# A change to a kernel

A Trainium2 kernel in raw Bass. Each change is traced through the code before it is run; then its result is given, and at the end why.

## The inputs

From the reference program:

~~~python
D_MODEL = 2048
BATCH = 1
SEQ = 256
DEPTH = 1
ATTN_WIDTH = D_MODEL // 2
ATTN_HEAD_DIM = 128
N_ATTN_HEADS = ATTN_WIDTH // ATTN_HEAD_DIM
SSM_WIDTH = D_MODEL - ATTN_WIDTH
SSM_HEAD_DIM = 64
N_SSM_HEADS = SSM_WIDTH // SSM_HEAD_DIM
N_SSM_GROUPS = 2
SSM_HEADS_PER_GROUP = N_SSM_HEADS // N_SSM_GROUPS
D_STATE = 128
SSM_CONV = 4
SSM_CHUNK = 256
SSM_CONV_CH = SSM_WIDTH + 2 * N_SSM_GROUPS * D_STATE
MOBA_BLOCK = 256
MOBA_TOPK = 3
MOBA_Q_CHUNK = 32
REL_BUCKETS = 32
REL_MAX_DIST = 128
FFN_DIM = 5632
FFN_CONV = 3
IN_COLS = 3 * ATTN_WIDTH + 2 * SSM_WIDTH + 2 * N_SSM_GROUPS * D_STATE + N_SSM_HEADS
EPS = 1e-6
GRID_W = 64
MEM_LEN = 256
NA_HEADS = 8
NA_HEAD_DIM = 128
NA_WIDTH = NA_HEADS * NA_HEAD_DIM
NA_ROWS_MAX = 8
NA_COLS = 16
MLA_HEADS = 8
MLA_Q_RANK = 512
MLA_KV_RANK = 256
MLA_NOPE_DIM = 128
MLA_ROPE_DIM = 64
MLA_V_DIM = 128
MLA_QK_DIM = MLA_NOPE_DIM + MLA_ROPE_DIM
MLA_WIDTH = MLA_HEADS * MLA_V_DIM
ROPE_THETA = 10000.0
Q_BLOCK = 128
X_HEADS = 4
def setup_inputs(seed=0):
    out = dict(first_inputs(seed))
    for name, value in second_inputs(seed + 1).items():
        if name != "x":
            out[name + "_2"] = value
    return out
def setup_inputs(seed=0):
    import zlib
    import numpy as np
    out = dict(_drawn_inputs(seed))
    spreads = {}
    factors = {'norm_mix_g': 2.761,
     'conv_ssm_b': 8.0,
     'd_skip': 4.111,
     'ssm_norm_g': 3.47,
     'norm_ffn_g': 3.278,
     'conv_ffn_b': 8.0,
     'ln_mix_2': 2.926,
     'q_norm_2': 8.0,
     'kv_norm_2': 4.916,
     'na_out_norm_2': 5.122,
     'mla_out_norm_2': 5.479,
     'ln_mem_2': 8.0,
     'mem_norm_2': 8.0,
     'ln_ffn_2': 5.037,
     'final_norm_2': 2.789}
    for name, (base, spread) in spreads.items():
        noise = np.random.default_rng([zlib.crc32(name.encode()), seed]).standard_normal(out[name].shape)
        drawn = base * np.exp(spread * noise) if base else spread * noise
        out[name] = __import__('jax').numpy.asarray(drawn.astype(out[name].dtype))
    for name, factor in factors.items():
        out[name] = (out[name] * factor).astype(out[name].dtype)
    return out
~~~

## The kernel

This version passes the check below. Parts that the changes do not touch are left out, as marked.

~~~python
from contextlib import ExitStack
import numpy as np
import concourse.bass as bass
from concourse import mybir
F32 = mybir.dt.float32
F32R = mybir.dt.float32r
I32 = mybir.dt.int32
ALU = mybir.AluOpType
ACT = mybir.ActivationFunctionType
AX_X = mybir.AxisListType.X
P = 128
D = 2048
S = 256
FF = 5632
FC = FF // P
EPS = 1e-6
MASKED = -3.0e38
TILE = 2048
HALF = TILE // 2
RAW = 4
SLOTS = 4
# ... lines 22 to 35 left out
H0 = {k: 2 * v for k, v in T0.items()}
# ... lines 37 to 39 left out
G0, _g = {}, 0
for _name, _n in GROUPS:
    G0[_name] = _g
    _g += _n
ADA_ORDER = [1, 0, 2, 4, 3, 5]
ADA_PSUM = 7
# ... lines 46 to 84 left out
def moba_at(u):
    return AL0["moba"] + u if u < 2 else AL0["moba2"] + u - 2
def tmp_before(name):
    return TMP0[name]
K0 = {"mem": 0, "mix": 4, "ffn": 8, "lnmix": 12, "qkv": 20, "lnmem": 22, "lnffn": 26}
NORM = {_n: _i + 1 for _i, _n in enumerate(["mem", "mix", "mixs", "moba", "ffn", "lnmix", "qkv", "na", "mla",
# ... lines 91 to 95 left out
           11: ["rot", H0["ukv"]], **{_i: [H0["ukv"] + _i - 11] for _i in range(12, 18)},
           18: [H0["wa2"] + 3], 19: [H0["wa2"] + 4], 20: [H0["wa2"] + 5, H0["wa2"] + 6],
           **{_i: [H0["wa2"] + _i - 14] for _i in range(21, 32)}}
def ssm_until(h):
    return H0["qkv"] + 6 + 26 * h // 16
def moba_until(i):
    if i < 8:
# ... lines 103 to 109 stand in the diff
            return n0 + (n1 - n0) * (h - a) // (b - a)
def block_program(nc, stream, ada, xT, memT, vecs, consts, onehot, relb, rpb_dram, fin_row, out, rel_small,
                  rel_dram, k_dram, v_dram):
    ctx = ExitStack()
    with ctx:
        def sb(name, shape, dt=F32):
            return ctx.enter_context(nc.sbuf_tensor(name, shape, dt))
        def sem(name):
            return ctx.enter_context(nc.semaphore(name))
        raw = sb("raw", [P, RAW, TILE])
        w_hi = sb("w_hi", [P, SLOTS, HALF], F32R)
        w_lo = sb("w_lo", [P, SLOTS, HALF], F32R)
        res = sb("res", [P, 16, S])
        a_both = sb("a_both", [P, 16, 2, S], F32R)
        a_hi, a_lo = a_both[:, :, 0, :], a_both[:, :, 1, :]
# ... lines 125 to 130 left out
        mod = sb("mod", [P, 6, 16])
        small = sb("small", [P, 64])
# ... lines 133 to 139 left out
        ada_acc = arena[:, 11264:13312]
# ... lines 141 to 151 left out
        bias = work[:, 0:1024].rearrange("p (r n) -> p r n", r=2)
# ... lines 153 to 159 left out
        ps = ctx.enter_context(nc.psum_tensor("ps", [P, 8, 512], F32))
# ... lines 161 to 166 left out
        row_a, row_b, row_c = rstd[:, 0:S], rstd[:, S:2 * S], rstd[:, 2 * S:3 * S]
# ... lines 168 to 189 left out
        def ffn_pair(p):
            return work[:, 2048 + p % 4 * 512:2560 + p % 4 * 512].rearrange("p (c t) -> p c t", t=S)
        def early(k):
            return arena[:, 10240 + k * S:10240 + (k + 1) * S]
        def ada_part(p):
            return ps[:, 4 + 2 * p:6 + 2 * p, :].rearrange("p b n -> p (b n)")
# ... lines 196 to 203 left out
        half_used = sem("half_used")
        evac = [sem("evac0"), sem("evac1")]
# ... lines 206 to 208 left out
        dve_step = sem("dve_step")
        fold_ready, dts_ready, zsq_ready = sem("fold_ready"), sem("dts_ready"), sem("zsq_ready")
        tmp_ready, ah_ready, al_ready = sem("tmp_ready"), sem("ah_ready"), sem("al_ready")
# ... lines 212 to 228 left out
            sem("seg_ready"), sem("seg_summed"), sem("decay_ready"), sem("m_ready"),
            sem("y_ready"), sem("y_done"))
        rot_ready, rot_done = sem("rot_ready"), sem("rot_done")
        out_ready, out_scaled, s_out = sem("out_ready"), sem("out_scaled"), sem("s_out")
        s_gain, rt_ready, rt_copied = sem("s_gain"), sem("rt_ready"), sem("rt_copied")
        last_y, fsq_ready, fin_ready = sem("last_y"), sem("fsq_ready"), sem("fin_ready")
        sq2_ready, sq2_done = sem("sq2_ready"), sem("sq2_done")
# ... lines 236 to 241 stand in the diff
        fg_ready, hsq_ready, gs_ready = sem("fg_ready"), sem("hsq_ready"), sem("gs_ready")
        def col(name, i=0, n=1):
            return vec[:, V0[name] + i:V0[name] + i + n]
        def const(name, a=0, b=None):
            width = dict(CONST)[name]
            return con[:, C0[name] + a:C0[name] + (width if b is None else b)]
        def acc(G):
            return ps[:, 2 * (G % 2):2 * (G % 2) + 2, :].rearrange("p b (c t) -> p (b c) t", t=S)
# ... lines 250 to 257 left out
        def ada_slot(n):
            at = ADA_AT[n] - 15360
            return arena[:, ADA_AT[n]:ADA_AT[n] + 1024] if at < 0 else work[:, 3072 + at:4096 + at]
        def head_out(u, chunks):
            if chunks == 1:
                return ps[:, 6 + u % 2:7 + u % 2, 0:S]
            return acc(u)[:, 0:chunks, :]
# ... lines 265 to 270 left out
        def _(sp):
            def stream_tile(t, first=False, i=None, step=4):
                if not first:
                    sp.wait_ge(lo_ready, 2 * t - 2 * RAW + 2 if i is None else i * 2 * step + (2 * t - 2 * RAW + 2))
                sp.dma_start(raw[:, t % RAW], stream[t if i is None else i * step + t])\
                  .then_inc(raw_landed[t % RAW], 16)
            def ada_row(n):
                if ADA_LAST[n] is not None:
                    sp.wait_ge(ada_used, ADA_LAST[n] + 1)
                if n == ADA_Z:
                    sp.wait_ge(sq2_done, 4)
                if ADA_AT[n] == 10240 and n < ADA_Q + 4:
                    sp.wait_ge(gram_ready, 2)
                if ADA_AT[n] == 15360 and n < ADA_Q + 4:
                    sp.wait_ge(al_ready, al_before("mix") + 4)
                if n == ADA_X:
                    sp.wait_ge(r_ready, NORM["mixs"])
                sp.dma_start(ada_slot(n), ada[n]).then_inc(ada_landed[ADA_SEM[n]], 16)
# ... lines 289 to 303 left out
            for t in range(4, T0["up"]):
# ... lines 305 to 309 left out
                if 14 <= t < 18:
                    q = t - 14
                    sp.dma_start(res[:, 4 * q:4 * q + 4, :], xT[:, 4 * q:4 * q + 4, :]).then_inc(s_res[q], 16)
# ... lines 313 to 321 left out
            with sp.Fori(0, 8) as g:
                for s in range(8):
                    stream_tile(101 + s, i=g, step=8)
                    if s % 2 == 0:
                        n = g * 4 + (160 + s // 2)
                        sp.wait_ge(ada_used, n - 1)
                        sp.dma_start(ada_slot(160 + s // 2 % 2), ada[n]).then_inc(ada_landed[s // 2 % 2], 16)
# ... lines 329 to 355 left out
        def _(pool):
            pool.memset(ones[:, :], 1.0).then_inc(ones_ready, 1)
            def low_part(h, i=None):
                pool.wait_ge(hi_ready, h + 1 if i is None else i * 8 + (h + 1))
                pool.tensor_tensor(w_lo[:, h % SLOTS], raw_half(h), w_hi[:, h % SLOTS].bitcast(F32),
                                   ALU.subtract).then_inc(lo_ready, 1)
# ... lines 362 to 367 left out
        def _(act):
# ... lines 369 to 380 left out
            def his(base, n, h=None):
                for i in range(n):
                    hi(h, base + i)
# ... lines 384 to 408 left out
            def exp_head(u):
                act.wait_ge(max_ready, u + 1)
                src = logit[:, u % 2, :] if u < 16 else ps[:, 4 + u % 2, :]
                for qt in range(2):
                    ins = act.activation(prob[:, u % 2, qt * S:(qt + 1) * S], src[:, qt * S:(qt + 1) * S],
                                         ACT.Exp, bias=small[:, 4 * (u % 2) + qt:4 * (u % 2) + qt + 1],
                                         scale=1.0 if u < 16 else 192 ** -0.5,
# ... lines 416 to 451 left out
            def mix_operand(q):
# ... lines 453 to 455 left out
                for j in range(4):
                    c = 4 * q + j
                    ins = act.activation(t[:, j, :], t[:, j, :], ACT.Identity, bias=mod[:, 1, c:c + 1],
                                         scale=mod[:, 0, c:c + 1])
# ... lines 460 to 528 left out
            for j in range(2):
# ... lines 530 to 533 left out
                act.activation(z_r[:, 4 * j:4 * j + 4, :], acc(G), ACT.Silu).then_inc(evac[G % 2], 1)
# ... lines 535 to 538 left out
            def qkv_out(g):
# ... lines 540 to 543 left out
                if g < 4:
                    act.copy(region(0, 16)[:, 4 * g:4 * g + 4, :], acc(G)).then_inc(evac[G % 2], 1)
# ... lines 546 to 548 left out
            def mixs_high(q):
                act.wait_ge(y_scaled, q + 1)
                act.wait_ge(half_used, hq + 46 + 2 * q)
                act.copy(a_hi[:, 8 + 4 * q:12 + 4 * q, :], z_r[:, 4 * q:4 * q + 4, :]).then_inc(ah_ready, 1)
# ... lines 553 to 604 left out
            beside(moba_until(15), H0["wa"])
# ... lines 606 to 609 left out
                    else:
                        G = G0[name] + q
                        act.wait_ge(evac[G % 2], G // 2 + 1)
                return wait
            ha, hu = H0["wa"], H0["up"]
            his(ha + 3, 1)
            for q in range(3):
# ... lines 617 to 636 stand in the diff
                act.activation(conv[:, par, 0:2, :], conv[:, par, 0:2, :], ACT.Silu).then_inc(silu_ready, 1)
            def hidden_high(name, n):
                if name == "down":
                    act.wait_ge(hid_ready, min(2 * n + 2, 22))
                elif n <= 10:
                    for G in (G0["gu"] + 2 * n, G0["gu"] + 2 * n + 1):
                        act.wait_ge(evac[G % 2], G // 2 + 1)
                act.wait_ge(half_used, H0[name] + (2 * n - 6 if n < 2 else 4 * (n - 1)))
                quad, a = n % 11, (n % 2) * 4
                act.copy(a_hi[:, a:a + 4, :], hidden[:, 4 * quad:4 * quad + 4, :]).then_inc(hs_ready, 1)
# ... lines 647 to 657 left out
            def second_sums(name, g, i=None):
                halves = H0[name] + 8 * g + 8
                act.wait_ge(half_used, halves if i is None else i * 16 + halves)
                taken = g - 1 if name == "up" else 22 + g - 3
                if taken > 0:
                    act.wait_ge(two_added, taken if i is None else i * 2 + taken)
# ... lines 664 to 679 left out
            def with_gain(name, q, gain):
                if q >= 2:
                    act.wait_ge(al_ready, al_before(name) + q - 1)
                k = tmp_before(name) + q
                gained(tmp_of(k), res[:, 4 * q:4 * q + 4, :], gain).then_inc(tmp_ready, 1)
# ... lines 685 to 723 left out
            act.wait_ge(sq2_done, K0["qkv"] + 2)
# ... lines 725 to 731 left out
            def side(i):
                if i == 2:
                    act.wait_ge(tmp_ready, t_qkv + 1)
                    act.wait_ge(half_used, hw2 + 58)
                    act.copy(a_hi[:, 8:12, :], ckv_r[:, 0:4, :]).then_inc(ah_ready, 1)
                if i == 3:
                    act.wait_ge(tmp_ready, t_qkv + 2)
                    act.wait_ge(half_used, hw2 + 59)
                    act.copy(a_hi[:, 12:14, :], ckv_r[:, 4:6, :]).then_inc(ah_ready, 1)
                if i in (14, 15):
# ... lines 742 to 746 left out
                    for t in range(2):
                        ins = act.activation(v2_r[:, t, 512 * j:512 * j + 512], acc_tok(G)[:, t, :], ACT.Copy,
                                             scale=tok(1, t))
# ... lines 750 to 793 left out
            def exp_x(u):
                act.wait_ge(max_ready, u + 1)
                for qt in range(2):
                    ins = act.activation(prob[:, u % 2, qt * S:(qt + 1) * S], ps[:, 4, qt * S:(qt + 1) * S],
                                         ACT.Exp, bias=small[:, 4 * (u % 2) + qt:4 * (u % 2) + qt + 1],
                                         scale=512 ** -0.5,
# ... lines 800 to 804 left out
            def xo_high(q, src):
                act.wait_ge(half_used, hx + 26 + 2 * q)
                act.copy(a_hi[:, 4 * q:4 * q + 4, :], src).then_inc(ah_ready, 1)
# ... lines 808 to 850 left out
            def gate_silu(par, g, i=None):
                act.wait_ge(gs_ready, g + 1 if i is None else i * 2 + (g + 1))
# ... lines 853 to 904 left out
            for q in range(2):
                for t in range(2):
                    y = res_tok(q)[:, t, :]
                    act.activation(y, y, ACT.Copy, scale=fin_y[:, t:t + 1]).then_inc(out_scaled, 1)
        @block.tensor
        def _(pe):
            def wait_half(h, i=None, step=0):
                pe.wait_ge(lo_ready, h + 1 if i is None else i * step + (h + 1))
            def half_T(h, out4, c0, first, last, chunks=4, inc=True):
                for k in range(2):
                    for f in range(chunks):
                        w = slice(k * 512 + f * P, k * 512 + (f + 1) * P)
                        o = out4[:, f, :]
                        pe.matmul(o, w_hi[:, h % SLOTS, w], a_hi[:, c0 + k, :], start=first and k == 0 and f % 2 == 0,
                                  stop=False, skip_group_check=True)
                        pe.matmul(o, w_hi[:, h % SLOTS, w], a_lo[:, c0 + k, :], start=False, stop=False,
                                  skip_group_check=True)
# ... lines 922 to 929 stand in the diff
                        pe.matmul(o, w_hi[:, h % SLOTS, w], a_both[:, c0 + k], start=first and k == 0,
                                  stop=False, skip_group_check=True)
                        mm = pe.matmul(o[:, 0, :], w_lo[:, h % SLOTS, w], a_hi[:, c0 + k, :], start=False,
                                       stop=last and k == 1, skip_group_check=True)
                mm.then_inc(half_used, 1)
            def group_two(name, g, i=None):
                G, h0 = G0[name] + g, H0[name] + 8 * g
                n = G // 2
                pe.wait_ge(evac[G % 2], n if i is None else i + n)
                for s in range(8):
                    wait_half(h0 + s, i, 16)
                    half_two(h0 + s, g, 2 * s, s == 0, s == 7)
            def half_N(h, out2, c0, first, last, width=512):
                for k in range(2):
                    for t in range(2):
                        w = slice(k * 512, k * 512 + width)
                        a = slice(t * P, (t + 1) * P)
                        pe.matmul(out2[:, t, 0:width], a_hi[:, c0 + k, a], w_hi[:, h % SLOTS, w],
                                  start=first and k == 0, stop=False, skip_group_check=True)
                        pe.matmul(out2[:, t, 0:width], a_lo[:, c0 + k, a], w_hi[:, h % SLOTS, w],
                                  start=False, stop=False, skip_group_check=True)
                        mm = pe.matmul(out2[:, t, 0:width], a_hi[:, c0 + k, a], w_lo[:, h % SLOTS, w],
                                       start=False, stop=last and k == 1, skip_group_check=True)
                mm.then_inc(half_used, 1)
            def al_quad(k):
                pe.wait_ge(al_ready, k)
            def group(kind, G, h0, al=None, i=None, chunks=4):
                n = G // 2
                pe.wait_ge(evac[G % 2], n if i is None else i + n) if (i is not None or n) else None
# ... lines 959 to 991 left out
            def ada_sum(s, bank=7, at=0):
                pe.wait_ge(fold_ready, 2 * s + 2)
                if s:
                    pe.wait_ge(mod_ready, s)
                blocks = folded[:, s % 2, :].rearrange("p (c r) -> p r c", r=4)
                for r in range(4):
                    mm = pe.matmul(ps[32 * r:32 * r + 32, bank, at:at + 16], const("fold"), blocks[:, r, :],
                                   start=True, stop=True, skip_group_check=True)
                mm.then_inc(ada_summed, 1)
            def row_sums(name, *sums_):
                pe.wait_ge(r_ready, NORM[name])
                for o, parts in sums_:
                    for k, r in enumerate(parts):
                        mm = pe.matmul(o, ones[:, :], r, start=k == 0, stop=k == len(parts) - 1,
                                       skip_group_check=True)
                mm.then_inc(r_summed, 1)
            def transposed(src, o):
                for t in range(2):
                    mm = pe.transpose(o[:, t * P:(t + 1) * P], src[:, t * P:(t + 1) * P], ident)
                mm.then_inc(tok_ps, 1)
# ... lines 1012 to 1041 left out
            for k in range(16):
# ... lines 1043 to 1045 left out
                mm = pe.matmul(o, w_lo[:, h % SLOTS, w], a_hi[:, k, :], start=False, stop=k == 15,
                               skip_group_check=True)
            mm.then_inc(half_used, 2)
            def turn_steps():
                pe.wait_ge(dt_copied, 1)
                for t in range(2):
                    mm = pe.transpose(acc_tok(G0["dt"])[:, 1, 16 * t:16 * t + 16], dt_row[:, t * P:(t + 1) * P],
# ... lines 1053 to 1071 left out
            pe.wait_ge(fold_ready, ADA_PSUM)
            for t in range(2):
                for hf in range(2):
                    for c in range(4):
                        mm = pe.transpose(ps[:, 4 + 2 * t + hf, c * P:(c + 1) * P],
                                          xs_r[:, 4 * hf + c, t * P:(t + 1) * P], ident)
                    mm.then_inc(xt_ready, 1)
# ... lines 1079 to 1081 left out
            for g in range(2):
                pe.matmul(ps[:, 4 + g, 0:S], bc_r[:, g, 0:P], bc_r[:, 2 + g, :], start=True, stop=True,
                          skip_group_check=True)
                pe.matmul(ps[:, 4 + g, S:S + P], bc_r[:, g, P:S], bc_r[:, 2 + g, P:S], start=True,
                          stop=True, skip_group_check=True).then_inc(gram_ready, 1)
            tri, after = const("tri"), const("after")
            def segment(h):
# ... lines 1089 to 1096 left out
                pe.matmul(o[:, P:S], ones[:, :], r[:, S:S + P], start=False, stop=True,
                          skip_group_check=True)
                pe.matmul(o[:, S:S + P], after, r[:, S:S + P], start=True, stop=True,
                          skip_group_check=True).then_inc(seg_summed, 1)
            def state_out(h):
# ... lines 1102 to 1111 left out
                pe.matmul(o[:, P:S], xtok(1, h * 64, 64), m[:, S:S + P], start=False, stop=True,
                          skip_group_check=True).then_inc(y_ready, 1)
# ... lines 1114 to 1128 left out
            def scores(u):
# ... lines 1130 to 1136 left out
                for qt in range(2):
                    o = ps[:, 4 + u % 2, qt * S:(qt + 1) * S]
                    a = slice(qt * P, (qt + 1) * P)
                    if u < 16:
                        mm = pe.matmul(o, q_r[:, h, a], k_r[:, h, :], start=True, stop=True, skip_group_check=True)
                    else:
                        lo = 64 * (h % 2)
                        pe.matmul(o, qn_r[:, h, a], kn_r[:, h, :], start=True, stop=False, skip_group_check=True)
                        mm = pe.matmul(o, ckv_r[lo:lo + 64, h // 2, a], ckv_r[lo:lo + 64, 6, :], start=False,
                                       stop=True, skip_group_check=True)
                mm.then_inc(s_ready, 1)
            def bank_free(u):
                if u >= 2:
                    pe.wait_ge(al_ready, moba_at(u - 2) + 1 if u < 10 else al_before("na") + u - 9)
            def turn(u):
# ... lines 1152 to 1155 left out
                for kt in range(2):
                    for qt in range(2):
                        mm = pe.transpose(ps[:, 6 + u % 2, kt * S + qt * P:kt * S + (qt + 1) * P],
                                          prob[:, u % 2, qt * S + kt * P:qt * S + (kt + 1) * P], ident)
                mm.then_inc(pt_ready, 1)
            def values(u):
# ... lines 1162 to 1167 left out
                for kt in range(2):
                    mm = pe.matmul(o, v[:, kt, h * P:(h + 1) * P], probT[:, u % 2, kt * S:(kt + 1) * S],
                                   start=kt == 0, stop=kt == 1, skip_group_check=True)
                mm.then_inc(o_ready, 1)
# ... lines 1172 to 1181 left out
                beside(moba_until(2 * u - 1), moba_until(2 * u))
                turn(u)
                beside(moba_until(2 * u), moba_until(2 * u + 1))
                if u:
                    values(u - 1)
            values(7)
            beside(moba_until(15), moba_until(15) + 3)
# ... lines 1189 to 1198 stand in the diff
                pe.matmul(ps[:, 4, 0:S], ones[:, :], early(k), start=k == 0, stop=False, skip_group_check=True)
            for p in range(2):
                if p:
                    pe.wait_ge(sq2_ready, K0["ffn"] + 4)
                else:
                    pe.wait_ge(last_sq, 1)
                for j in range(2 * p, 2 * p + 2):
# ... lines 1206 to 1216 stand in the diff
                    group_two("up", g, i)
            group_two("up", 20)
            for s in range(8):
                wait_half(H0["up"] + 168 + s)
                if s == 0:
                    G = G0["up"] + 21
                    pe.wait_ge(evac[G % 2], G // 2)
                if s == 6:
                    G = G0["up"] + 20
                    pe.wait_ge(evac[G % 2], G // 2 + 1)
                    ada_sum(5, 0)
                half_two(H0["up"] + 168 + s, 21, 2 * s, s == 0, s == 7)
            def down(name, hs0):
# ... lines 1230 to 1232 left out
                def step(half, n, i, first, last):
                    par = n % 2
                    base_n = base + 4 * n
                    pe.wait_ge(hl_ready, hs0 + n + 1 if i is None else i * 2 + (hs0 + n + 1))
                    for s in range(4):
                        cg, kp = s // 2, s % 2
                        if first and kp == 0 and half == 0:
                            pe.wait_ge(evac[sets[cg]], (G + cg) // 2)
                        if first and s == 0 and half == 0 and name == "down":
# ... lines 1242 to 1258 left out
            def win2_half(n):
# ... lines 1260 to 1266 left out
                c0 = (2 * s + 8) % 16
# ... lines 1268 to 1271 left out
            def rotate(name, G, chunks):
                pe.wait_ge(evac[G % 2], G // 2)
                for j, c in enumerate(chunks):
                    mm = pe.matmul(acc(G)[:, j, :], const("rot"), ckv_r[:, c, :], start=True, stop=True,
                                   skip_group_check=True)
                mm.then_inc(rot_ready, 1)
# ... lines 1278 to 1369 left out
            def scores_x(u):
# ... lines 1371 to 1374 left out
                for qt in range(2):
                    for c in range(4):
                        mm = pe.matmul(ps[:, 4, qt * S:(qt + 1) * S], qx_r[:, 4 * x + c, qt * P:(qt + 1) * P],
                                       kx_r[:, 4 * x + c, :], start=c == 0, stop=c == 3, skip_group_check=True)
                mm.then_inc(s_ready, 1)
            def turn_x(u):
                pe.wait_ge(p_ready, u + 1)
                pe.wait_ge(pt_copied, u)
                for kt in range(2):
                    for qt in range(2):
                        mm = pe.transpose(ps[:, 5, kt * S + qt * P:kt * S + (qt + 1) * P],
                                          prob[:, u % 2, qt * S + kt * P:qt * S + (kt + 1) * P], ident)
                mm.then_inc(pt_ready, 1)
            def values_x(u):
# ... lines 1389 to 1392 left out
                if x == 3:
                    pe.wait_ge(al_ready, al_before("xo") + 3)
                for c in range(4):
                    for kt in range(2):
                        w = slice((4 * x + c) * P, (4 * x + c + 1) * P)
                        mm = pe.matmul(x_out()[:, c, :], vx_r[:, kt, w], probT[:, u % 2, kt * S:(kt + 1) * S],
                                       start=kt == 0, stop=kt == 1, skip_group_check=True)
                mm.then_inc(o_ready, 1)
# ... lines 1401 to 1426 left out
            def turn_residual(q):
                if q >= 2:
                    pe.wait_ge(rt_copied, q - 1)
                for t in range(2):
                    for j in range(4):
                        mm = pe.transpose(turned_quad(q)[:, t, j * P:(j + 1) * P],
                                          res[:, 4 * q + j, t * P:(t + 1) * P], ident)
                mm.then_inc(rt_ready, 1)
# ... lines 1435 to 1452 left out
        def _(dve):
            linked = [0]
            def link(ins):
                linked[0] += 1
                ins.then_inc(dve_step, 1)
            def settle(extra=None):
                dve.wait_ge(dve_step, linked[0] if extra is None else extra + linked[0])
            def chunked(ap):
                return ap.rearrange("p (c t) -> p c t", t=S)
            def ada_row(n):
                hs, k, p = n // 16, n % 16, n // 16 % 2
# ... lines 1464 to 1476 stand in the diff
                    dve.wait_ge(ada_used, n + 1)
                    fold_half(hs, a)
            def fold_half(hs, sums):
                s, p = hs // 2, hs % 2
                at = 13312 if hs >= 10 else 12288 if hs == 8 else 11264
                t = arena[:, at:at + 1024]
                dve.wait_ge(fold_ready, hs) if hs else None
                link(dve.transpose(t, sums))
                settle()
                if s >= 2:
                    dve.wait_ge(ada_summed, s - 1)
                dve.tensor_reduce(folded[:, s % 2, 32 * p:32 * p + 32], t.rearrange("p (b i) -> p b i", i=32), AX_X,
                                  ALU.add).then_inc(fold_ready, 1)
            rows_done = [0]
            def ada_rows(until):
                for n in range(rows_done[0], until):
                    ada_row(n)
                rows_done[0] = max(rows_done[0], until)
            def ada_mod(s, bank=7, at=0):
                dve.wait_ge(ada_summed, s + 1)
                sl = ADA_ORDER[s]
                dve.tensor_tensor(mod[:, s, :], ps[:, bank, at:at + 16], col("b_ada", 16 * sl, 16), ALU.add)\
                   .then_inc(mod_ready, 1)
                dve.wait_ge(mod_ready, s + 1)
                if sl in (1, 4):
                    g = col("mix_g" if sl == 1 else "ffn_g", 0, 16)
                    dve.scalar_tensor_tensor(out=mod[:, s, :], in0=mod[:, s, :], scalar=1.0, in1=g,
                                             op0=ALU.add, op1=ALU.mult).then_inc(mod_scaled, 1)
                    dve.wait_ge(mod_scaled, 1 if sl == 1 else 2)
            def root(v, u, y):
                link(dve.tensor_scalar(u.bitcast(I32), v.bitcast(I32), 1, None, ALU.logical_shift_right))
                settle()
                link(dve.tensor_scalar(y.bitcast(I32), u.bitcast(I32), -1.0, float(0x5F3759DF), ALU.mult,
                                       ALU.add))
                settle()
                for _ in range(3):
                    link(dve.scalar_tensor_tensor(out=u, in0=v, scalar=-0.5, in1=y, op0=ALU.mult,
                                                  op1=ALU.mult))
                    settle()
                    link(dve.tensor_tensor(u, u, y, ALU.mult))
                    settle()
                    link(dve.scalar_tensor_tensor(out=y, in0=u, scalar=1.5, in1=y, op0=ALU.add,
                                                  op1=ALU.mult))
                    settle()
            def means(name, *sums_):
                dve.wait_ge(r_summed, NORM[name])
                for v, width in sums_:
                    link(dve.tensor_scalar(v, v, 1.0 / width, EPS, ALU.mult, ALU.add))
                settle()
            def add_up(k, dst, n=4):
                dve.wait_ge(sq2_ready, k + 1)
                dve.tensor_reduce(dst, sq2(k, n).rearrange("p c t -> p t c"), AX_X, ALU.add).then_inc(sq2_done, 1)
            def parts_ready(k):
                dve.wait_ge(sq2_done, k + 1)
                dve.engine_nop().then_inc(r_ready, 1)
            def low(name, q, at, src):
                dve.wait_ge(ah_ready, al_before(name) + q + 1)
                dve.tensor_tensor(a_lo[:, at:at + 4, :], src, a_hi[:, at:at + 4, :].bitcast(F32),
                                  ALU.subtract).then_inc(al_ready, 1)
# ... lines 1536 to 1539 left out
            def token_scaled(name, q, n):
                if q >= 2:
                    dve.wait_ge(al_ready, al_before(name) + q - 1)
                dve.tensor_tensor(tmp_of(tmp_before(name) + q), res_quad(q), over_chunks(row_a, 4), ALU.mult)\
                   .then_inc(xr_ready, 1)
            def out_rows(dst, G, row, halves, n=4):
                dve.wait_ge(half_used, halves)
                dve.tensor_tensor(dst, acc(G)[:, 0:n, :], over_chunks(row, n), ALU.mult).then_inc(evac[G % 2], 1)
# ... lines 1548 to 1582 left out
            def head_low(u, at, gain, n):
                dve.wait_ge(ah_ready, n)
                dve.scalar_tensor_tensor(out=a_lo[:, at, :], in0=ps[:, 6 + u % 2, 0:S], scalar=gain,
                                         in1=a_hi[:, at, :].bitcast(F32), op0=ALU.mult, op1=ALU.subtract)\
                   .then_inc(al_ready, 1)
            def heads_sum(n, src, dst):
                dve.wait_ge(hsq_ready, n)
                dve.tensor_reduce(dst, src.rearrange("p c t -> p t c"), AX_X, ALU.add).then_inc(r_ready, 1)
            def residual(q, src, halves, signal, gate=None):
                dve.wait_ge(half_used, halves)
                r = res[:, 4 * q:4 * q + 4, :]
                if gate is None:
                    ins = dve.tensor_tensor(r, src, r, ALU.add)
                else:
                    for j in range(4):
                        ins = dve.scalar_tensor_tensor(out=r[:, j, :], in0=src[:, j, :],
# ... lines 1599 to 1601 left out
            def hidden_low(hs0, n):
                dve.wait_ge(hs_ready, hs0 + n + 1)
                quad, a = n % 11, (n % 2) * 4
                dve.tensor_tensor(a_lo[:, a:a + 4, :], hidden[:, 4 * quad:4 * quad + 4, :],
                                  a_hi[:, a:a + 4, :].bitcast(F32), ALU.subtract).then_inc(hl_ready, 1)
# ... lines 1607 to 1616 left out
            def convolve(dst, src, w, b, taps, signal, extra=None):
                for c in range(4):
                    link(dve.tensor_scalar(dst[:, c, :], src[:, c, :], w(c, taps - 1), b(c), ALU.mult,
                                           ALU.add))
                for shift in range(1, taps):
                    settle(extra)
                    for c in range(4):
                        ins = dve.scalar_tensor_tensor(out=dst[:, c, shift:S], in0=src[:, c, 0:S - shift],
                                                       scalar=w(c, taps - 1 - shift),
                                                       in1=dst[:, c, shift:S], op0=ALU.mult, op1=ALU.add)
                        if shift < taps - 1:
                            link(ins)
                ins.then_inc(signal, 1)
            def conv_ssm(name, g, j, par):
                G = G0[name] + g
                dve.wait_ge(half_used, H0[name] + 8 * g + 8)
                if j == 2:
                    dve.wait_ge(silu_ready, 1)
                convolve(conv[:, par], acc(G), lambda c, t: col("cs_w", 4 * (4 * j + c) + t),
                         lambda c: col("cs_b", 4 * j + c), 4, evac[G % 2])
# ... lines 1637 to 1642 stand in the diff
            for q in range(4):
                low_of_ring("mem", q, 4 * q)
            add_up(0, early(0))
            add_up(1, early(1))
            ada_rows(2)
            dve.wait_ge(rel_ps, 1)
            settle()
# ... lines 1650 to 1653 left out
            ada_rows(4)
            v, u = ps[:, 7, 0:S], ps[:, 7, S:2 * S]
            means("mem", (v, D))
            root(v, u, row_c)
            dve.engine_nop().then_inc(row_ready, 1)
            def boundary(s):
                if s == 0:
                    means("mix", (ps[:, 6, 0:S], D))
                    root(ps[:, 6, 0:S], ps[:, 6, S:2 * S], row_a)
                    ada_rows(46)
                ada_mod(s)
# ... lines 1665 to 1694 left out
            hx, hb, hq, hw, ha = H0["xs"], H0["bz"], H0["qkv"], H0["wb"], H0["wa"]
# ... lines 1696 to 1703 left out
            dve.wait_ge(half_used, H0["dt"] + 2)
# ... lines 1705 to 1707 left out
            for t in range(2):
                ins = dve.tensor_tensor(dts[:, 0, 16 * t:16 * t + 16], acc_tok(G)[:, 1, 16 * t:16 * t + 16],
# ... lines 1710 to 1740 left out
            for t in range(2):
                ins = dve.scalar_tensor_tensor(out=dts[:, 11, 16 * t:16 * t + 16],
# ... lines 1743 to 1749 left out
            for g in range(2):
                dve.tensor_tensor(gram[:, g, 0:S], ps[:, 4 + g, 0:S], tri, ALU.mult)
                ins = dve.tensor_tensor(gram[:, g, S:S + P], ps[:, 4 + g, S:S + P], tri[:, 0:P], ALU.mult)
            ins.then_inc(gram_masked, 1)
            dve.wait_ge(gram_masked, 1)
            def mixing(h):
# ... lines 1756 to 1758 left out
                for t, (a, b) in enumerate([(0, S), (S, S + P)]):
                    ins = dve.scalar_tensor_tensor(out=mix_m[:, h % 2, a:b], in0=ps[:, 6 + h % 2, a:b],
# ... lines 1761 to 1783 left out
            dve.engine_nop().then_inc(r_ready, 1)
# ... lines 1785 to 1788 left out
            for c in range(8):
                g = c // 4
                ins = dve.scalar_tensor_tensor(out=z_r[:, c, :], in0=z_r[:, c, :], scalar=col("ssm_g", c),
# ... lines 1792 to 1794 left out
            def moba_low(u):
                head_low(u, u, col("attn_g", u), moba_at(u) + 1)
            def mixs_low(q):
                low("mixs", q, 8 + 4 * q, z_r[:, 4 * q:4 * q + 4, :])
            def residual_part(name, q, gate):
                G = G0[name] + q
                residual(q, acc(G), H0[name] + 4 * q + 4, evac[G % 2], gate)
            front(0)
            back(0)
            for u in range(8):
# ... lines 1805 to 1809 left out
                if u == 5:
                    residual_part("wb", 0, 2)
                if u == 7:
                    residual_part("wb", 1, 2)
                rows_to(moba_until(2 * u))
                if u == 3:
                    mixs_low(1)
# ... lines 1817 to 1824 stand in the diff
            dve.engine_nop().then_inc(row_ready, 1)
            residual_part("wb", 3, 2)
# ... lines 1827 to 1833 stand in the diff
                                                   in1=row_b, op0=ALU.mult, op1=ALU.mult)
                link(ins)
                settle()
                return dve.tensor_tensor(res_quad(q)[:, a:b, :], acc(G)[:, a:b, :], res_quad(q)[:, a:b, :], ALU.add)
            for q in range(3):
                G = G0["wa"] + q
                wa_out(q, 0, 4).then_inc(evac[G % 2], 1)
                rows_to(ha + 4 * q + 4)
                if q:
                    add_up(K0["ffn"] + q - 1, early(q - 1))
            add_up(K0["ffn"] + 2, early(2))
# ... lines 1845 to 1880 stand in the diff
                dve.tensor_tensor(o, o, low_sums(g), ALU.add).then_inc(two_added, 1)
                dve.wait_ge(two_added, n + 1 if i is None else i * 2 + (n + 1))
            def up_conv(g, i=None, extra=None):
                G = G0["up"] + g
                both_sums(g, g, i)
                if g >= 2:
                    dve.wait_ge(hid_ready, g - 1 if i is None else i * 2 + (g - 1))
                def column(name, n, k):
                    if i is None:
# ... lines 1890 to 1893 left out
            def up_gate(g, i=None):
                base = 3 + g + 1
                dve.wait_ge(silu_ready, base if i is None else i * 2 + base)
                o = hidden[:, 2 * g:2 * g + 2, :] if i is None else hidden[:, bass.ds(i * 4 + 2 * g, 2), :]
                dve.tensor_tensor(o, conv[:, g % 2, 0:2, :], conv[:, g % 2, 2:4, :], ALU.mult)\
                   .then_inc(hid_ready, 1)
            def last_slice_rows(i):
                for s in range(4):
# ... lines 1902 to 1904 left out
                    a = ada_acc[:, s % 2 * 1024:(s % 2 + 1) * 1024]
                    dve.scalar_tensor_tensor(out=a, in0=ada_slot(160 + s % 2),
                                             scalar=small[:, bass.ds(i * 2 + (16 + s // 2), 1)], in1=a,
                                             op0=ALU.mult, op1=ALU.add).then_inc(ada_used, 1)
            dve.wait_ge(fold_ready, 10)
            link(dve.memset(ada_acc, 0.0))
            hu = H0["up"]
# ... lines 1912 to 1937 left out
            def residual_row(q, src, halves, signal, count, row):
                dve.wait_ge(half_used, halves)
# ... lines 1940 to 1942 left out
                dve.tensor_tensor(res_quad(q), res_quad(q), t, ALU.add).then_inc(signal, 1)
# ... lines 1944 to 1953 left out
            def gated_out(q, halves, signal):
                dve.wait_ge(half_used, halves)
                for a in range(2):
                    if a:
                        settle()
                    for j in range(4):
                        r = res[:, 4 * q + j, :]
                        ins = dve.scalar_tensor_tensor(out=r, in0=acc_two(q)[:, j, a, :],
# ... lines 1962 to 1982 left out
            dve.tensor_tensor(row_a, row_b, row_c, ALU.mult).then_inc(row_ready, 1)
# ... lines 1984 to 1987 left out
            for q in range(4):
                ins = dve.tensor_tensor(res_quad(q), res_quad(q), over_chunks(row_c, 4), ALU.mult)
# ... lines 1990 to 2164 left out
            def token_out(q, halves, signal):
                o = acc_tok(G0["down2"] + q) if q < 2 else ps[:, 2 * q:2 * q + 2, :]
                dve.wait_ge(half_used, halves)
                for t in range(2):
                    y = res_tok(q)[:, t, :]
                    ins = dve.scalar_tensor_tensor(out=y, in0=o[:, t, :], scalar=tok(0, t), in1=y, op0=ALU.mult,
# ... lines 2171 to 2205 left out
    both = np.stack([gate.reshape(k, -1, 256), value.reshape(k, -1, 256)], axis=2)
# ... lines 2207 to 2212 left out
    after = (p[:, None] > p[None, :]).astype(np.float32)
# ... lines 2214 to 2240 left out
def _layout(a):
# ... lines 2242 to 2252 left out
    up = a["w_up"][0]
# ... lines 2254 to 2300 left out
~~~

## The check

Each version is built for the chip and then run in the instruction-level simulator with its race detector on. The run must end, and the outputs must be finite and agree with the reference within bounds. A version can fail by a data race, a semaphore race, a deadlock, NaN or inf, wrong values, a read of memory that it has not written, or a refusal by the build. The simulator fills memory that was never written with NaN and refuses most reads of bytes that still belong to an earlier tile.

## Change 1, to the kernel above

~~~diff
--- before.py
+++ after.py
@@ -103,7 +103,8 @@
         return H0["qkv"] + 40 + i + 1
     return H0["wb"] + 12 * (i - 7) // 8
 ROW_POINTS = [(-1, 0), (3, 2), (58, 64), (62, 66), (92, 98), (105, 112), (111, 112), (129, 128), (130, 128),
-              (138, 140), (146, 140), (166, 152), (182, 160), (186, 160)]
+              (138, 140), (146, 140), (164, 150), (168, 154), (176, 160), (186, 160)]
+ADA_BACK = 150
 def rows_by(h):
     for (a, n0), (b, n1) in zip(ROW_POINTS, ROW_POINTS[1:]):
         if a <= h <= b:
@@ -236,6 +237,7 @@
         r_ready, r_summed, row_ready = sem("r_ready"), sem("r_summed"), sem("row_ready")
         tok_ps, tok_ready = sem("tok_ps"), sem("tok_ready")
         last_res, last_sq = sem("last_res"), sem("last_sq")
+        wa_pair, sqrt_ready = sem("wa_pair"), sem("sqrt_ready")
         fs_ready, fh_ready, fl_ready = sem("fs_ready"), sem("fh_ready"), sem("fl_ready")
         xr_ready, mod_scaled = sem("xr_ready"), sem("mod_scaled")
         lc_ready, two_added = sem("lc_ready"), sem("two_added")
@@ -617,20 +619,24 @@
                 his(ha + 4 + 4 * q, 4)
                 residual_ready("wa")(q)
                 square2(K0["ffn"] + q, res_quad(q))
-            his(ha + 16, 4)
             k = K0["ffn"] + 3
             act.wait_ge(sq2_done, k - 1)
+            act.activation(small[:, 37:38], small[:, 36:37], ACT.Sqrt)
             for p in range(2):
                 act.wait_ge(last_res, p + 1)
                 act.activation(sq2(k)[:, 2 * p:2 * p + 2, :], res_quad(3)[:, 2 * p:2 * p + 2, :], ACT.Square)\
                    .then_inc(sq2_ready if p else last_sq, 1)
-            for p in range(8):
-                act.wait_ge(fs_ready, p + 1)
-                act.wait_ge(half_used, hu)
-                for j in range(2):
-                    c = 2 * p + j
-                    ins = act.activation(a_hi[:, c, :], ffn_pair(p)[:, j, :], ACT.Identity, bias=mod[:, 4, c:c + 1])
-                ins.then_inc(fh_ready, 1)
+                if p == 0:
+                    his(ha + 16, 4)
+            act.wait_ge(r_summed, NORM["ffn"])
+            act.activation(row_a, ps[:, 4, 0:S], ACT.Sqrt, scale=1.0 / D, bias=small[:, 36:37]).then_inc(sqrt_ready, 1)
+            act.activation(row_b, ps[:, 4, 0:S], ACT.Identity, scale=1.0 / D, bias=small[:, 36:37]).then_inc(sqrt_ready, 1)
+            for c in range(16):
+                act.wait_ge(fs_ready, c + 1)
+                if c == 0:
+                    act.wait_ge(half_used, hu)
+                act.activation(a_hi[:, c, :], ffn_pair(c // 2)[:, c % 2, :], ACT.Identity, bias=mod[:, 4, c:c + 1])\
+                   .then_inc(fh_ready, 1)
             his(hu + 4, 4)
             def ffn_silu(par, G, i=None):
                 act.wait_ge(evac[G % 2], G // 2 + 1 if i is None else i + (G // 2 + 1))
@@ -922,8 +928,10 @@
                         mm = pe.matmul(o, w_lo[:, h % SLOTS, w], a_hi[:, c0 + k, :], start=False,
                                        stop=last and k == 1, skip_group_check=True)
                 mm.then_inc(half_used, 1)
-            def half_two(h, g, c0, first, last):
+            def half_two(h, g, c0, first, last, chunks_ready=None):
                 for k in range(2):
+                    if chunks_ready is not None:
+                        pe.wait_ge(fl_ready, chunks_ready + k)
                     for f in range(4):
                         w = slice(k * 512 + f * P, k * 512 + (f + 1) * P)
                         o = acc_two(g)[:, f]
@@ -1189,10 +1197,32 @@
             pe.wait_ge(exp_done, 8)
             row_sums("moba", (ps[:, 5, 0:S], [early(0)]))
             beside(moba_until(15) + 3, H0["wa"])
-            for n in range(16):
+            for n in range(12):
                 if n < 4:
                     al_quad(moba_at(2 * n + 1) + 1)
                 half_of("T", "wa", n, 4, 0)
+            G = G0["wa"] + 3
+            pe.wait_ge(evac[G % 2], G // 2)
+            for p in range(2):
+                for s in range(4):
+                    h = H0["wa"] + 12 + s
+                    if p == 0:
+                        wait_half(h)
+                    for k in range(2):
+                        for f in range(2 * p, 2 * p + 2):
+                            w = slice(k * 512 + f * P, k * 512 + (f + 1) * P)
+                            o, c = acc(G)[:, f, :], 2 * s + k
+                            pe.matmul(o, w_hi[:, h % SLOTS, w], a_hi[:, c, :], start=c == 0 and f % 2 == 0, stop=False,
+                                      skip_group_check=True)
+                            pe.matmul(o, w_hi[:, h % SLOTS, w], a_lo[:, c, :], start=False, stop=False,
+                                      skip_group_check=True)
+                            mm = pe.matmul(o, w_lo[:, h % SLOTS, w], a_hi[:, c, :], start=False, stop=c == 7,
+                                           skip_group_check=True)
+                    if p == 1:
+                        mm.then_inc(half_used, 1)
+                if p == 0:
+                    mm.then_inc(wa_pair, 1)
+            ada_sum(4)
             pe.wait_ge(row_ready, 2)
             pe.wait_ge(r_ready, NORM["ffn"])
             for k in range(3):
@@ -1206,11 +1236,9 @@
                     mm = pe.matmul(ps[:, 4, 0:S], ones[:, :], sq2(K0["ffn"] + 3)[:, j, :], start=False, stop=j == 3,
                                    skip_group_check=True)
             mm.then_inc(r_summed, 1)
-            ada_sum(4)
             for n in range(8):
-                pe.wait_ge(fl_ready, n + 1)
                 wait_half(H0["up"] + n)
-                half_two(H0["up"] + n, 0, 2 * n, n == 0, n == 7)
+                half_two(H0["up"] + n, 0, 2 * n, n == 0, n == 7, 2 * n + 1)
             group_two("up", 1)
             with pe.Fori(0, 9) as i:
                 for g in range(2, 4):
@@ -1464,13 +1492,14 @@
                 if k == 0 and hs >= 2:
                     dve.wait_ge(fold_ready, hs - 1 if hs < ADA_PSUM else hs)
                 dve.wait_ge(ada_landed[ADA_SEM[n]], 16 * ADA_TURN[n])
-                a = ada_part(p) if hs < ADA_PSUM else ada_acc[:, p * 1024:(p + 1) * 1024]
+                old = ada_part(p) if hs < ADA_PSUM or n > ADA_BACK else ada_acc[:, p * 1024:(p + 1) * 1024]
+                a = ada_part(p) if n == ADA_BACK else old
                 ck = small[:, 16 + k:17 + k]
                 if k == 0:
                     ins = dve.tensor_scalar(a, ada_slot(n), ck, None, ALU.mult)
                 else:
                     dve.wait_ge(ada_used, n)
-                    ins = dve.scalar_tensor_tensor(out=a, in0=ada_slot(n), scalar=ck, in1=a,
+                    ins = dve.scalar_tensor_tensor(out=a, in0=ada_slot(n), scalar=ck, in1=old,
                                                    op0=ALU.mult, op1=ALU.add)
                 ins.then_inc(ada_used, 1)
                 if k == 15:
@@ -1637,6 +1666,7 @@
             G = G0["msum"]
             dve.engine_nop().then_inc(evac[G % 2], 1)
             link(dve.memset(tab_row[:, S:REL], MASKED))
+            dve.memset(small[:, 36:37], EPS)
             dve.wait_ge(s_vec, 16)
             dve.tensor_tensor(fin_ln, col("fin_g", 0, 16), col("lnmix_g", 0, 16), ALU.mult)
             dve.wait_ge(c_ready, 1)
@@ -1817,8 +1847,12 @@
                 if u:
                     moba_low(u - 1)
             moba_low(7)
+            dve.wait_ge(al_ready, moba_at(7) + 1)
+            ada_rows(151)
             heads_sum(8, q_r, early(0))
+            ada_rows(152)
             residual_part("wb", 2, 2)
+            ada_rows(154)
             v = ps[:, 5, 0:S]
             means("moba", (v, 1024))
             root(v, ps[:, 5, S:2 * S], row_b)
@@ -1827,7 +1861,10 @@
             ada_rows(156)
             def wa_out(q, a, b):
                 G = G0["wa"] + q
-                dve.wait_ge(half_used, ha + 4 * q + 4)
+                if q == 3 and a == 0:
+                    dve.wait_ge(wa_pair, 1)
+                else:
+                    dve.wait_ge(half_used, ha + 4 * q + 4)
                 for j in range(a, b):
                     o = acc(G)[:, j, :]
                     ins = dve.scalar_tensor_tensor(out=o, in0=o, scalar=mod[:, 2, 4 * q + j:4 * q + j + 1],
@@ -1845,36 +1882,39 @@
             parts_ready(10)
             G = G0["wa"] + 3
             wa_out(3, 0, 2).then_inc(last_res, 1)
-            link(wa_out(3, 2, 4))
+            ins = wa_out(3, 2, 4)
+            ins.then_inc(last_res, 1)
+            ada_mod(4)
+            dve.wait_ge(last_res, 2)
+            dve.engine_nop().then_inc(evac[G % 2], 1)
+            dve.wait_ge(r_summed, NORM["ffn"])
+            dve.engine_nop().then_inc(sq2_done, 1)
+            dve.wait_ge(sqrt_ready, 1)
+            link(dve.reciprocal(row_a, row_a))
             settle()
-            dve.engine_nop().then_inc(last_res, 1)
-            dve.engine_nop().then_inc(evac[G % 2], 1)
-            v = ps[:, 4, 0:S]
-            means("ffn", (v, D))
-            dve.engine_nop().then_inc(sq2_done, 1)
-            root(v, ps[:, 4, S:2 * S], row_a)
-            ada_mod(4)
-            def ffn_scaled(p):
-                for j in range(2):
-                    c = 2 * p + j
-                    ins = dve.scalar_tensor_tensor(out=ffn_pair(p)[:, j, :], in0=res[:, c, :], scalar=mod[:, 3, c:c + 1],
-                                                   in1=row_a, op0=ALU.mult, op1=ALU.mult)
-                ins.then_inc(fs_ready, 1)
-            def ffn_low(p):
-                dve.wait_ge(fh_ready, p + 1)
-                for j in range(2):
-                    c = 2 * p + j
-                    ins = dve.scalar_tensor_tensor(out=a_lo[:, c, :], in0=ffn_pair(p)[:, j, :], scalar=mod[:, 4, c:c + 1],
-                                                   in1=a_hi[:, c, :].bitcast(F32), op0=ALU.add, op1=ALU.subtract)
-                ins.then_inc(fl_ready, 1)
+            dve.wait_ge(sqrt_ready, 2)
+            link(dve.scalar_tensor_tensor(out=row_b, in0=row_b, scalar=-0.5, in1=row_a, op0=ALU.mult, op1=ALU.mult))
+            settle()
+            link(dve.tensor_tensor(row_b, row_b, row_a, ALU.mult))
+            settle()
+            link(dve.scalar_tensor_tensor(out=row_a, in0=row_b, scalar=1.5, in1=row_a, op0=ALU.add, op1=ALU.mult))
+            settle()
+            def ffn_scaled(c):
+                if c >= 8:
+                    dve.wait_ge(fl_ready, c - 7)
+                dve.scalar_tensor_tensor(out=ffn_pair(c // 2)[:, c % 2, :], in0=res[:, c, :], scalar=mod[:, 3, c:c + 1],
+                                         in1=row_a, op0=ALU.mult, op1=ALU.mult).then_inc(fs_ready, 1)
+            def ffn_low(c):
+                dve.wait_ge(fh_ready, c + 1)
+                dve.scalar_tensor_tensor(out=a_lo[:, c, :], in0=ffn_pair(c // 2)[:, c % 2, :], scalar=mod[:, 4, c:c + 1],
+                                         in1=a_hi[:, c, :].bitcast(F32), op0=ALU.add, op1=ALU.subtract)\
+                   .then_inc(fl_ready, 1)
             ffn_scaled(0)
             ffn_scaled(1)
-            for p in range(8):
-                ffn_low(p)
-                if p < 6:
-                    if p >= 2:
-                        dve.wait_ge(fl_ready, p - 1)
-                    ffn_scaled(p + 2)
+            for c in range(16):
+                ffn_low(c)
+                if c < 14:
+                    ffn_scaled(c + 2)
             def both_sums(g, n, i=None):
                 dve.wait_ge(lc_ready, n + 1 if i is None else i * 2 + (n + 1))
                 o = acc_two(g)[:, :, 0, :]
~~~

### Trace

1. The hunks, in order.
- ROW_POINTS: ada rows 150 to 160 are paced differently; new `ADA_BACK = 150`.
- New semaphores `wa_pair`, `sqrt_ready`.
- ACT: `his(ha + 16, 4)` moves inside the `p` loop. A dummy `Sqrt` reads `small[:, 36:37]` and writes `small[:, 37:38]`. Two activations read `ps[:, 4, 0:S]` into `row_a` and `row_b`. `fs_ready` and `fh_ready` now count chunks.
- PE `half_two`: optional wait on `fl_ready`.
- PE: the last "wa" group is written out by column pair, with `wa_pair`; `ada_sum(4)` (bank 7) moves earlier.
- PE: "up" group 0 waits per chunk.
- DVE `ada_row`: rows from 150 accumulate in `ada_part(p)` in PSUM.
- DVE: `dve.memset(small[:, 36:37], EPS)`, with no increment.
- DVE: a wait on `al_ready`, then `ada_rows(151)`, `(152)`, `(154)`.
- DVE `wa_out`: waits on `wa_pair` for q=3, a=0.
- DVE: `means`/`root` replaced by a reciprocal and one Newton step; `ada_mod(4)` earlier; chunked `ffn_scaled`/`ffn_low`.

2. The last "wa" group. `acc(G)` is two banks seen as four chunks of 256, so f=0,1 lie in the first bank and f=2,3 in the second. At p=0 `start` is set at c=0, f=0; at p=1 at c=0, f=2. Each bank gets one start, and f=1 and f=3 find cleared bits and overwrite. DVE's `wa_out(3, 0, 2)` works on the first bank while PE writes the second, so these two do not collide. `half_used` gets four increments in p=1, as before. Halves ha+12 to ha+15 occupy four slots together, which fits `SLOTS = 4`. `wa_pair` sits on the last matmul of p=0, and the Trainium skill page "TensorE: Matmul & The Clock Gate" states that matmuls finish in program order.

3. Does moving `his(ha + 16, 4)` close a cycle? It follows the wait `last_res >= 1`, which needs `wa_pair`, which needs halves up to ha+15, issued by `his(ha + 4 + 8, 4)` at q=2. The body of `hi` is left out. PE p=1 waits on nothing, so the slots are freed regardless. No cycle shows.

4. Ada rows. Row 150: hs=9, k=6, p=1; `old` is `ada_acc[:, 1024:2048]`, `a` is `ada_part(1)` = `ps[:, 6:8]`. Rows 151 to 159 use banks 6 and 7 for both. Rows 160 and above go through `last_slice_rows`. Is row 150 issued while attention heads still use banks 6 and 7? `rows_to(moba_until(14))` is the last call in the loop: `moba_until(14)` = `H0["wb"] + 12*7//8` = wb+10. The last slice streams from tile 101, half 202 = up+16, so up=186, matching the final ROW_POINT. `half_used >= hu` with ha+16 gives wa=170, and four "wb" groups of four halves give wb=154. So h=164 and `rows_by(164)` = 150: rows 0 to 149 only. Row 150 follows `dve.wait_ge(al_ready, moba_at(7) + 1)`, which covers `moba_low(7)`, the read of bank 7, and through `ah_ready` the ACT copy. PE's next printed writes go to bank 5 and `acc`, banks 0 to 3.

5. `ada_sum(4)` writes `ps[:, 7, 0:16]`, inside `ada_part(1)`. It waits `fold_ready >= 10`, the increment on the `tensor_reduce` of `fold_half(9, a)`, which follows the settled transpose that reads banks 6 and 7. Is row 159 issued before DVE blocks on PE? `rows_to(ha + 4*q + 4)` at q=1 is h=178, where `rows_by` gives 160. DVE then reaches `ada_mod(4)` with `ada_summed >= 5` obtainable. `ADA_ORDER[4]` = 3, so `mod[:, 4]` is final at `mod_ready` 5, which DVE waits for before any `fs_ready` increment that ACT consumes.

6. The epsilon cell. The memset carries no increment, but ACT's first read follows `sq2_done >= k - 1` = 10, raised by much later DVE instructions, with many `settle()` waits between. Columns 16 to 31 hold `ck`; the softmax bias uses 0 to 5. Whether left-out lines use columns 36 or 37 cannot be seen. The dummy `Sqrt` output has no printed reader.

7. The statistic in bank 4. ACT waits `r_summed >= NORM["ffn"]` and reads `ps[:, 4, 0:S]` twice. DVE no longer touches bank 4 here. `row_a` becomes sqrt(v), `row_b` becomes v; DVE forms y = 1/sqrt(v), then -0.5·v·y·y + 1.5 times y, the same step as `root`, each link settled. The next PE write to bank 4 may be `acc_two(g)`, whose definition is left out; it waits `fl_ready >= 1`, downstream of `sqrt_ready >= 2`.

8. ACT overwrites `row_b`. The last readers are the `wa_out` scalings with `in1=row_b`. `wa_out(3, 2, 4)` settles its scalings, then its add increments `last_res` to 2, which ACT waits for at p=1 before the overwrite. `row_a` was last read far earlier in the printed lines, in the "mix" stage, also behind `last_res`.

9. `last_res` counts. Increments come from the add of `wa_out(3, 0, 2)` and the add of `wa_out(3, 2, 4)`, both on DVE, with a wait and a settle between them. ACT waits 1 then 2; DVE waits 2 before the nop that raises `evac`. That nop also covers the first add. The removed `means("ffn")` wait on `r_summed` is restored before the `sq2_done` nop. The count of `linked` changes consistently, since `settle` reads it at build time.

10. Chunk pipeline. `ffn_pair(c // 2)` has four slots, so chunk c reuses the bytes of chunk c-8. `ffn_scaled(8)` waits `fl_ready >= 1`, meaning `ffn_low(0)`, which itself waited `fh_ready >= 1`, so both readers of chunk 0 are finished. `ffn_scaled(15)` waits 8, `ffn_low(7)`. `ffn_low(c)` reads what `ffn_scaled(c)` wrote, ordered through `fs_ready` and `fh_ready`. PE waits `2n+1+k` = chunk index + 1, from 1 to 16. ACT's write to `a_hi[:, 0]` waits `half_used >= hu`, reached by the fourth p=1 increment; later chunks follow that wait on the same queue, and `a_lo` follows through `fh_ready`.

11. Do later stages reuse the three counters? `fs_ready`, `fh_ready` and `fl_ready` now end at 16 where they ended at 8. The second FFN uses `gs_ready` in the printed names; no printed later wait uses the three, and the diff adjusts none. The second-stage bodies are left out.

12. Operands. Row 150 reads two SBUF tensors and writes fp32 to PSUM; later rows take one PSUM input. `dve.transpose` from PSUM is the form used for hs < 7. The Trainium skill page "ScalarE: Activation LUTs" warns that the sqrt table has a loose budget, measured at 58 ULP; the Newton step squares that error away. `fold_half` for hs=9 writes arena 11264:12288, vacated by hs=8.

13. Weighing. No printed line leads to a fault. The riskiest new access is row 150 writing banks 6 and 7 after attention, closed by `dve.wait_ge(al_ready, moba_at(7) + 1)`, with `ada_sum(4)` closed by `fold_ready >= 10`. Next comes the ACT overwrite of `row_b`, closed by `last_res >= 2`. The remaining doubt lies in left-out uses of `small` and of the chunk counters. The forecast is a pass.

Verdict before the run: it passes the check (chance of passing: 66 in 100).

### Result

The version passed the check. It also gave the right result on a Trainium2 chip.

## Why change 1 passed

A near version failed with a data race:

~~~text
PsumBankConflict: PSUM bank conflict (core 0): Activation READ(ps) and the earlier DVE WRITE(ps) both use PSUM bank 4, partitions 0-31, and nothing orders them: the earlier instruction is DVE instruction #497 and engine Activation is only synchronized with DVE instructions through #493.
Prior Instruction I-16812 : DVE TensorScalarPtr out=[dt.float32@ps_set+2304:[[4096, 128], [1, 256]]] in=[dt.float32@ps_set+2048:[[4096, 128], [1, 256]], 0.00048828125, 0.000001] op0=AluOpType.mult reverse0=False op1=AluOpType.add reverse1=False apply_transpose=False is_tensor_scalar_addr=False is_scalar_tensor_tensor=False is_tensor_tensor_scan=False negate_second_output=False  update:S[dve_step]++1
[cut]
~~~

From that version to this one:

~~~diff
--- before.py
+++ after.py
@@ -631,4 +631,5 @@
             act.wait_ge(r_summed, NORM["ffn"])
             act.activation(row_a, ps[:, 4, 0:S], ACT.Sqrt, scale=1.0 / D, bias=small[:, 36:37]).then_inc(sqrt_ready, 1)
+            act.activation(row_b, ps[:, 4, 0:S], ACT.Identity, scale=1.0 / D, bias=small[:, 36:37]).then_inc(sqrt_ready, 1)
             for c in range(16):
                 act.wait_ge(fs_ready, c + 1)
@@ -1889,10 +1890,9 @@
             dve.wait_ge(r_summed, NORM["ffn"])
             dve.engine_nop().then_inc(sq2_done, 1)
-            mean = ps[:, 4, S:2 * S]
-            link(dve.tensor_scalar(mean, ps[:, 4, 0:S], 1.0 / D, EPS, ALU.mult, ALU.add))
             dve.wait_ge(sqrt_ready, 1)
             link(dve.reciprocal(row_a, row_a))
             settle()
-            link(dve.scalar_tensor_tensor(out=row_b, in0=mean, scalar=-0.5, in1=row_a, op0=ALU.mult, op1=ALU.mult))
+            dve.wait_ge(sqrt_ready, 2)
+            link(dve.scalar_tensor_tensor(out=row_b, in0=row_b, scalar=-0.5, in1=row_a, op0=ALU.mult, op1=ALU.mult))
             settle()
             link(dve.tensor_tensor(row_b, row_b, row_a, ALU.mult))
~~~

The most fragile place is PSUM bank 4 after `r_summed` reaches `NORM["ffn"]`, because ScalarE now reads the sum of squares there.

The near version kept a VectorE `tensor_scalar` that read `ps[:, 4, 0:S]` and wrote `mean = ps[:, 4, S:2 * S]`. It and the `Sqrt` both waited only on `r_summed`, and `dve.wait_ge(sqrt_ready, 1)` came after it. The message names that write, I-16812 (offset 2304 = 4·512 + 256, scale 0.00048828125 = 1/2048). The message does not name the ScalarE instruction, but the `Sqrt` is the only printed ScalarE read of bank 4 in that window.

The rule comes from the Trainium skill page "PSUM — Partial Sum Buffer": two engines must not use one bank and quadrant at the same time, even at disjoint columns. The message agrees.

In the passing version, `act.activation(row_b, ps[:, 4, 0:S], ACT.Identity, ...)` puts the mean plus epsilon in SBUF. Between the sum and the "up" matmuls, ScalarE alone touches bank 4 in the printed lines. `dve.wait_ge(sqrt_ready, 2)` orders VectorE's read of `row_b`, which ScalarE overwrote only after `last_res >= 2`.

In the original kernel `means` and `root` used bank 4 from VectorE alone.

The page measured status 1004 and wrong data for such pairs; no run of the near version on a chip is shown.

The trace in hindsight. Step 7 decided it: "DVE no longer touches bank 4 here", though it did not state the bank rule behind that.

Step 4 is false once: "`rows_to(moba_until(14))` is the last call in the loop". `mixs_low(1)` and `moba_low(u - 1)` are printed after it in the loop. The count holds: h = 164 gives 150 rows. Step 1 is too narrow in "ada rows 150 to 160 are paced differently": the segment from (146, 140) now ends at (164, 150) and not at (166, 152), so rows 140 to 150 are paced slightly later too.

Steps resting on left-out lines: 3 (`hi`), 4 (`H0` inferred), 5 (`rows_to`), 6 (`small` columns 36 and 37), 7 (`acc_two`), 11 (later counter waits). The simulator pass and the right chip result settle these doubts for the runs made.

To carry over. When a change moves a PSUM read to another engine, list every engine that touches that bank in the same window, disjoint columns included, and check that a semaphore orders each pair or that one engine alone is left.
